# A change to a kernel

A Trainium2 kernel in raw Bass for eight cores. Each change is traced through the code before it is run; then its result is given, and at the end why.

## The inputs

From the reference program:

~~~python
D_MODEL = 2048
BATCH = 4
SEQ = 2048
DEPTH = 1
DEC_BATCH = 32
DEC_SEQ = 4
PAST_LEN = 8192
PAGE_SIZE = 128
HEAD_DIM = 128
HEADS_PER_GROUP = 4
DIL_GROUPS = ((128, 1), (512, 4), (2048, 16))
N_GROUPS = len(DIL_GROUPS)
N_HEADS = N_GROUPS * HEADS_PER_GROUP
ATT_WIDTH = N_HEADS * HEAD_DIM
ATT_OUT = HEADS_PER_GROUP * HEAD_DIM
SPAN = 128
ATT_SCALE = HEAD_DIM ** -0.5
ROT_DIM = HEAD_DIM // 4
ROPE_THETA = 500000.0
D_CONV = D_MODEL // 2
CONV_WIDTH = 31
FFN_HIDDEN = ((8 * D_MODEL + 3 * 256 - 1) // (3 * 256)) * 256
NORM_EPS = 1e-6
LN_EPS = 1e-5
IN_COLS = 2 * D_CONV + 3 * ATT_WIDTH + 2 * D_MODEL
kernel_name = "gated_conformer_dilated_swa_decoder_step"
def setup_inputs(seed: int = 0) -> dict:
    key = jax.random.key(seed)
    ks = iter(jax.random.split(key, 40))
    f32 = jnp.float32
    def nrm(shape, scale):
        return jax.random.normal(next(ks), shape, f32) * scale
    inp = {}
    inp['x_prompt'] = nrm((BATCH, SEQ, D_MODEL), 1.0)
    inp['x_sample'] = nrm((DEC_BATCH, DEC_SEQ, D_MODEL), 1.0)
    inp['state_conv'] = nrm((DEPTH, DEC_BATCH, CONV_WIDTH - 1, D_CONV), 1.0)
    for win, _ in DIL_GROUPS:
        wb = min(win, PAST_LEN)
        inp['cache_k_w%d' % win] = nrm((DEPTH, DEC_BATCH, wb, HEADS_PER_GROUP, HEAD_DIM), 1.0)
        inp['cache_v_w%d' % win] = nrm((DEPTH, DEC_BATCH, wb, HEADS_PER_GROUP, HEAD_DIM), 1.0)
    inp['g_mix'] = 1.0 + nrm((DEPTH, D_MODEL), 0.02)
    inp['w_in'] = nrm((DEPTH, D_MODEL, IN_COLS), D_MODEL ** -0.5)
    inp['b_glu'] = nrm((DEPTH, 2 * D_CONV), 0.02)
    inp['w_dw'] = nrm((DEPTH, CONV_WIDTH, D_CONV), CONV_WIDTH ** -0.5)
    inp['b_dw'] = nrm((DEPTH, D_CONV), 0.02)
    inp['ln_g'] = 1.0 + nrm((DEPTH, D_CONV), 0.02)
    inp['ln_b'] = nrm((DEPTH, D_CONV), 0.02)
    inp['w_pw'] = nrm((DEPTH, D_CONV, D_MODEL), D_CONV ** -0.5)
    inp['b_pw'] = nrm((DEPTH, D_MODEL), 0.02)
    inp['w_o_att'] = nrm((DEPTH, ATT_OUT, D_MODEL), ATT_OUT ** -0.5)
    inp['w_out'] = nrm((DEPTH, D_MODEL, D_MODEL), D_MODEL ** -0.5)
    inp['g_ffn'] = 1.0 + nrm((DEPTH, D_MODEL), 0.02)
    inp['w_gate'] = nrm((DEPTH, D_MODEL, FFN_HIDDEN), D_MODEL ** -0.5)
    inp['w_up'] = nrm((DEPTH, D_MODEL, FFN_HIDDEN), D_MODEL ** -0.5)
    inp['w_down'] = nrm((DEPTH, FFN_HIDDEN, D_MODEL), FFN_HIDDEN ** -0.5)
    inp['g_final'] = 1.0 + nrm((D_MODEL,), 0.02)
    return inp
~~~

## The kernel

This version passes the check below. Parts that the changes do not touch are left out, as marked.

~~~python
import contextlib
import numpy as np
import concourse.bass as bass
import concourse.mybir as mybir
from concourse.bass_utils import run_bass_kernel_spmd
F32 = mybir.dt.float32
BF16 = mybir.dt.bfloat16
AF = mybir.ActivationFunctionType
ALU = mybir.AluOpType
AX = mybir.AxisListType
D = 2048
KC = 16
# ... lines 13 to 30 left out
class Sched:
# ... lines 32 to 40 left out
        self.base = {}
# ... lines 42 to 52 left out
    def sbuf(self, name, off, words, dt=F32):
        assert 0 <= off and off + words <= NWORDS, (name, off, words)
        h = self.nc.alloc_sbuf_tensor_at(self.tag + name, [128, words if dt == F32 else 2 * words], dt,
                                         offset=SB_BASE + 4 * off, align_bytes=4)
        self.base[h.name] = off
        return h[:, :]
# ... lines 59 to 69 left out
        rowb = 1
# ... lines 71 to 73 left out
        p0, off = divmod(ap.offset, row)
# ... lines 75 to 100 left out
    def _wait(self, eng, sem, val):
# ... lines 102 to 107 left out
        self.q[eng].append(lambda e: e.wait_ge(s, val))
# ... lines 109 to 171 left out
    def op(self, eng, fn, *_):
        rec = _Rec()
        fn(rec)
        meth, a, kw = rec.call
        outs, ins = self._aps(rec.call)
        wr = [r for r in map(self.region, outs) if r]
        rd = [r for r in map(self.region, ins) if r]
        for sem, val in self._gather(rd, wr, [], []).items():
            self._wait(eng, sem, val)
        nm = 'p_' + eng
        self.cnt[nm] += 1
        s = self.sems[nm]
        self.q[eng].append(lambda e: getattr(e, meth)(*a, **kw).then_inc(s, 1))
        self._note((nm, self.cnt[nm]), eng, rd, wr, [], [], False)
    def dma(self, queue, out, in_, reads=(), writes=(), after=(), **kw):
        names, idx = self.rings[queue]
# ... lines 188 to 203 left out
        self.q[queue].append(lambda e: e.dma_start(out=out, in_=in_, **kw).then_inc(s, 16))
# ... lines 205 to 210 left out
def emit(nc, flag, second, first):
# ... lines 212 to 219 left out
    with nc.Block() as block:
        @block.tensor
        def _(e):
            both(e, 'pe')
        @block.scalar
        def _(e):
            both(e, 'act')
        @block.vector
        def _(e):
            both(e, 'dve')
        @block.gpsimd
        def _(e):
            both(e, 'pool')
        @block.sync
        def _(e):
            both(e, 'sp')
def v3(ap, a):
    return ap.rearrange("p (a b) -> p a b", a=a)
# ... lines 238 to 258 left out
CW = 232
HB = 1056 + 12288
def emit_role(nc, sems, PS, io, second):
    H = second
    SW = 0 if H else 32
    TOK = 1024 + SW
    HTW = 2048 if H else 1056
# ... lines 266 to 349 stand in the diff
            return
        kind, t = order[i]
# ... lines 352 to 354 left out
        else:
            src = io['xhalo' if kind == 'h' else 'xown']
# ... lines 357 to 365 left out
    lidx = {}
    for i, e_ in enumerate(ring):
        lidx[e_] = i
# ... lines 369 to 371 left out
    def wview(L):
        return v3(W[L % 3], 16)
    def load(L, parts=2, after=()):
# ... lines 375 to 378 left out
        if e_[0] in ('p', 'out'):
            src, c0 = (w_in, e_[1]) if e_[0] == 'p' else (io['w_out'], 512 * e_[1])
# ... lines 381 to 394 left out
    t_ = load(0, parts=4)
# ... lines 396 to 412 left out
    def setup_rest():
        S.op('dve', lambda e: e.tensor_copy(out=mb, in_=mst))
        S.op('dve', lambda e: e.memset(onesb, 1.0))
        for i in range(4):
            S.op('dve', lambda e: e.tensor_copy(out=idr[32 * i:32 * i + 32, :], in_=identf[32 * i:32 * i + 32, 32 * i:32 * i + 32]))
        for a in range(3):
            S.op('pe', lambda e: e.transpose(out=PS[3][:, a * 128:(a + 1) * 128], in_=vraw[:, a, :], identity=identf))
# ... lines 420 to 426 stand in the diff
        S.op('act', lambda e: e.activation(out=s_[2], in_=s_[1], func=AF.Exp, scale=-0.5))
        S.op('dve', lambda e: e.scalar_tensor_tensor(out=dst, in0=src, scalar=s_[2], in1=gbc0[0:np_, :], op0=ALU.mult, op1=ALU.mult))
        for j in range(i + 1, len(order)):
            if xslot[j] == xslot[i]:
                xload(j)
                break
    def T(i, half, bank):
        kind, t = order[i]
        np_ = 32 if kind == 's' else 128
        c0 = SC if kind == 's' else (128 * t if kind == 'h' else OWN + 128 * t)
# ... lines 437 to 443 stand in the diff
        else:
            S.op('dve', lambda e: e.tensor_copy(out=dst, in_=src_))
# ... lines 446 to 454 left out
    def rope(b, tb, dst, np_=128):
        i = rctr[0] % 2
        rctr[0] += 1
        a_, b_ = ra[i][0:np_], rb[i][0:np_]
        ps = PS[b][0:np_, :]
        ps3, d3 = v3(ps, 4), v3(dst, 4)
# ... lines 461 to 469 stand in the diff
        for h in range(4):
            S.op('pe', lambda e: e.transpose(out=bk[:, h * 128:(h + 1) * 128], in_=src[:, h * 128:(h + 1) * 128], identity=identb))
# ... lines 472 to 508 left out
    def q_pass(g, first, slot, pre=nothing):
        L = lidx[('p', O1 + 512 * g)]
        blks = blocks_of(0, H)
        off = len(blks) - 8
# ... lines 513 to 523 left out
    def k_pass(g, first, slot):
        L = lidx[('p', O2 + 512 * g)]
# ... lines 526 to 543 left out
    def v_pass(g, first, slot, mid=nothing):
        L = lidx[('p', O3 + 512 * g)]
# ... lines 546 to 587 left out
        for i, blk in enumerate(blks):
# ... lines 589 to 604 left out
                pv(i - 1)
            slot(i)
# ... lines 607 to 651 stand in the diff
            for a in range(8):
                for g in range(4):
                    S.op('pe', lambda e: e.matmul(PS[4 + hf][32 * g:32 * g + 32, :], lhsT=dgc[i_][:, 4 * a + g, :], rhs=U4[i_][:, g, a + 512 * hf:a + 512 * hf + 512], start=(a == 0), stop=(a == 7)))
            S.op('act', lambda e: e.activation(out=cT[:, n, 512 * hf:512 * hf + 512], in_=PS[4 + hf][:, :], func=AF.Identity, bias=vcol(R_BDW + n)))
    def stat_add(n):
# ... lines 657 to 660 left out
        S.op('dve', lambda e: e.tensor_tensor(out=ysum, in0=cT[:, 0, :] if n == 1 else ysum, in1=cT[:, n, :], op=ALU.add))
        S.op('dve', lambda e: e.tensor_tensor(out=ysq, in0=ysq, in1=sqt, op=ALU.add))
# ... lines 663 to 669 stand in the diff
        else:
            S.dma('sp', bass.AP(io['convs'].tensor, 26 * 1024 + 128 * n, [[30 * 1024, 8], [1024, 4], [1, 128]]), rb_)
    def conv_hist(n):
        c_ = uc[n % 2]
        for a in range(2):
            S.op('pe', lambda e: e.transpose(out=PS[6][:, 128 + 120 * a:248 + 120 * a], in_=straw[0:120, a, 128 * n:128 * n + 128], identity=identf[0:120, 0:120]))
        S.op('act', lambda e: e.copy(out=c_[:, :, 0:30], in_=PS[6][:, 128:368].rearrange("p (s r) -> p s r", r=30)))
        S.op('act', lambda e: e.copy(out=c_[:, :, 30:34], in_=u2[n % 2][:, 320:352].rearrange("p (s j) -> p s j", j=4)))
    def conv_sample(n):
        c_ = uc[n % 2]
# ... lines 680 to 684 left out
    def conv_all(n):
        conv(n)
        if not H:
            conv_sample(n)
        stat_add(n)
    def glu_start():
        S.dma('sp', wtap, io['wtap'])
        if not H:
            S.dma('sp', straw[0:120], io['state'].rearrange("(a p) c -> p a c", p=120))
        for i in range(2):
            S.op('dve', lambda e: e.memset(ubb[i][:, 1054:1056], 0.0))
# ... lines 696 to 701 stand in the diff
        for ph in range(4):
            L = lidx[('glu', ph)]
            wa, wb_ = hview(L, 0), hview(L, 1)
            def mm(ti, n4, which, bank):
                c0, nc_ = TGG[ti]
# ... lines 707 to 709 left out
            def ev(ti, n4, pa, pb_):
                c0, nc_ = TGG[ti]
# ... lines 712 to 715 left out
                dst = u2[n % 2][:, 0:nc_] if ti == 2 else ubb[n % 2][:, U0 + c0:U0 + c0 + nc_]
                S.op('dve', lambda e: e.scalar_tensor_tensor(out=dst, in0=PS[pa][:, 0:nc_], scalar=vcol(R_BGLU + n), in1=sg_, op0=ALU.add, op1=ALU.mult))
                if ti == 2:
                    last = nc_ if H else 320
# ... lines 720 to 731 stand in the diff
            if ph == 0:
                pre(0, 0)
# ... lines 734 to 742 left out
            for ti, n4 in seq:
# ... lines 744 to 751 left out
                ev(ti, n4, pa, pa + 1)
                if (ti, n4) in behind:
# ... lines 754 to 759 stand in the diff
        S.op('pe', lambda e: e.matmul(PS[b + 1][:, 0:w_], lhsT=onesf, rhs=ysq[:, c0:c0 + w_], start=True, stop=True))
    def stat_ev(ci, b):
        c0, w_ = TGN[ci]
        m_, v_, t_ = ysum[:, c0:c0 + w_], ysq[:, c0:c0 + w_], tt[0][:, 0:w_]
# ... lines 764 to 798 stand in the diff
            prot[0] += 1
            ws = [wview(lidx[('p', o_ + 512 * g)]) for o_ in (O1, O2, O3)]
# ... lines 801 to 813 left out
            S.dma('sp', bass.AP(sqd[g].tensor, 0, [[512, 8], [4096, 4], [1, 512]]), sqkv[0:32, :], writes=[('sq', g, 0)])
# ... lines 815 to 821 left out
        have = [False] * 3
        bat, kun = [], []
        for g in range(3):
# ... lines 825 to 828 left out
            for ss, ii in lst:
                bat.append((g, ss, ii))
                kun += [(len(bat) - 1, g, s, i, (s - ss[0]) if g == 0 else (i - ii[0])) for s in ss for i in ii]
# ... lines 832 to 839 stand in the diff
            return t[g][ss[0]].rearrange("(p q) c -> p q c", q=GROUPS[g][1])[:, ii[0]:ii[0] + 2, :]
        def kfetch():
            cur = kun[ks['do']][0] if ks['do'] < len(kun) else len(bat)
            while ks['load'] < len(bat) and ks['load'] <= cur + 2:
                g, ss, ii = bat[ks['load']]
                B_ = Kr[ks['load'] % 3]
                if ss is None:
                    if not have[g]:
                        return
                    S.dma('sp', B_[:, 0, :], bass.AP(sqd[g].tensor, 0, [[512, 32], [0, 4], [1, 512]]), reads=[('sq', g, 0)])
                    S.dma('sp', B_[:, 1, :], bass.AP(sqd[g].tensor, 32 * 512, [[0, 4], [512, 32], [1, 512]]), reads=[('sq', g, 1)])
                else:
# ... lines 852 to 864 stand in the diff
            S.op('act', lambda e: e.activation(out=PnA[:, g, :], in_=SnA[:, g, :], func=AF.Exp, scale=SCALE))
            if g == 0:
# ... lines 867 to 871 left out
            S.op('dve', lambda e: e.tensor_tensor(out=v3(PnX, 4), in0=mkap(PnA[:, g, 0:1], [[1, 4], [0, 32]]), in1=mkap(selT[:, 0:1], [[0, 4], [1, 32]]), op=ALU.mult))
            S.op('dve', lambda e: e.tensor_copy(out=PnXb[:, g, :], in_=PnX))
# ... lines 874 to 880 stand in the diff
                    return
                bi, g, s, i, sub = kun[ks['do']]
# ... lines 883 to 886 left out
                B_ = Kr[bi % 3]
                t_ = uP[ks['do'] % 2]
# ... lines 889 to 892 left out
                else:
                    bk = banks[ks['do'] % len(banks)]
                    r = 4 * s + i
                    S.op('pe', lambda e: e.matmul(PS[bk][:, :], lhsT=mkap(idr[0:96, r:r + 1], [[0, 128]]), rhs=q3[g][0:96, :], start=True, stop=True))
                    S.op('dve', lambda e: e.tensor_tensor(out=t_, in0=PS[bk][:, :], in1=B_[:, sub, :], op=ALU.mult))
# ... lines 898 to 936 stand in the diff
            S.op('dve', lambda e: e.tensor_scalar(out=rds, in0=PS[6][:, 0:128], scalar1=1e-38, scalar2=None, op0=ALU.max))
# ... lines 938 to 952 left out
            S.dma('act', d_, s_)
# ... lines 954 to 1027 stand in the diff
        for g in (1, 2):
            tail = q_pass(g, tail, nothing)
            tail = k_pass(g, tail, nothing)
            tail = v_pass(g, tail, nothing)
    else:
# ... lines 1033 to 1070 left out
        def slot_v(n):
            def f(i):
# ... lines 1073 to 1122 stand in the diff
        w2a, w2b = w2v[jh % 2]
        cs = slice(256 * jh, 256 * (jh + 1))
        S.dma('pool', w2a, io['w_pw'][:, cs].rearrange("(k p) n -> p k n", p=128))
        S.dma('pool', w2b, io['w_o'][:, cs].rearrange("(k p) n -> p k n", p=128))
    def tanhs(it):
        return dly[it % (ND + 1)]
    def gate(it):
        n, (c0, nc_) = its[it]
        wsl = slice((n % 2) * 128, (n % 2) * 128 + 128)
        for i in range(2):
            b = 2 * (it % 2) + i
            wg = hview(lidx[('gate', n // 2)], i)
            for k in range(KC):
                S.op('pe', lambda e: e.matmul(PS[b][:, 0:nc_], lhsT=wg[:, k, wsl], rhs=hT[:, k, OWN + c0:OWN + c0 + nc_], start=(k == 0), stop=(k == KC - 1)))
            S.op('act', lambda e: e.activation(out=tanhs(it)[i][:, 0:nc_], in_=PS[b][:, 0:nc_], func=AF.Tanh, scale=0.5))
        if it % PER == PER - 1:
            done(('gate', it // PER))
    def mix(it):
        n, (c0, nc_) = its[it]
# ... lines 1142 to 1156 left out
    if H:
# ... lines 1158 to 1166 left out
        prompt_norm(2)
        prompt_norm(3)
# ... lines 1169 to 1241 stand in the diff
        S.dma('sp', gbc, io['gb'][row:row + 1, :].partition_broadcast(128))
    def load_gs(row):
# ... lines 1244 to 1278 left out
    def out_sample(p):
        bk = pctr[0] % 6
# ... lines 1281 to 1286 left out
    def T5(t):
        for half_ in range(2):
            bk = psb(6 + half_)
            for c in range(8):
                cc = 8 * half_ + c
                S.op('pe', lambda e: e.transpose(out=bk[:, c * 128:(c + 1) * 128], in_=hb5[t % 2][:, cc * 128:(cc + 1) * 128], identity=identb))
            dst, src_ = hfT[:, 8 * half_:8 * half_ + 8, 128 * t:128 * (t + 1)], v3(bk, 8)
# ... lines 1294 to 1298 left out
        bk = psb(6)
# ... lines 1300 to 1306 left out
        dst = HW[hctr[0] % 8].rearrange("p (k n) -> p k n", k=kc)
# ... lines 1308 to 1339 left out
        c0, nc_ = TGN[ci]
# ... lines 1341 to 1368 left out
        bk = 4 + itd[0] % 4
# ... lines 1370 to 1377 left out
    for i, (n4, ci) in enumerate(order_gu):
# ... lines 1379 to 1388 left out
    for hs in range(NHS):
        last = hs == NHS - 1
# ... lines 1391 to 1432 left out
    S.drain('sp')
    return S
def build_program():
    nc = bass.Bass("TRN2", target_bir_lowering=False)
    def din(name, shape, dt=F32):
        return nc.dram_tensor(name, list(shape), dt, kind="ExternalInput").ap()
    def dout(name, shape):
        return nc.dram_tensor(name, list(shape), F32, kind="ExternalOutput").ap()
    io = {}
# ... lines 1442 to 1445 left out
        io[name] = din(name, shape)
# ... lines 1447 to 1461 left out
    io['dnd'] = nc.dram_tensor("dnd", [4, 1024], F32).ap()
    io['sqd'] = [nc.dram_tensor("sqkv%d" % g, [96, 512], F32).ap() for g in range(3)]
    with contextlib.ExitStack() as st:
        sems = {nm: st.enter_context(nc.semaphore(nm)) for nm in Sched.names()}
        PS = [st.enter_context(nc.psum_tensor("ps%d" % i, [128, 512], F32)) for i in range(8)]
        out = []
        for second in (True, False):
            io['tab'] = [tabs[g][:, 0:64 * len(blocks_of(g, second))] for g in range(3)]
            out.append(emit_role(nc, sems, PS, io, second))
# ... lines 1471 to 1485 left out
    cst = np.zeros((128, CW), np.float32)
# ... lines 1487 to 1505 left out
    b, half = c // 2, c % 2
# ... lines 1507 to 1555 left out
        b, half = c // 2, c % 2
# ... lines 1557 to 1589 left out
~~~

## The check

Each version is built for the chip and then run in the instruction-level simulator with its race detector on. The run must end, and the outputs must be finite and agree with the reference within bounds. A version can fail by a data race, a semaphore race, a deadlock, NaN or inf, wrong values, a read of memory that it has not written, or a refusal by the build. The simulator fills memory that was never written with NaN and refuses most reads of bytes that still belong to an earlier tile.

## Change 1, to the kernel above

~~~diff
--- before.py
+++ after.py
@@ -266,84 +266,86 @@
     OWN = 1024 if H else 0
     SC = 1024
     TGN = [(0, 512), (512, 512)] if H else [(0, 352), (352, 352), (704, 352)]
-    TGG = [(0, 352), (352, 352), (704, 350)] if H else TGN
+    TGG = [(0, 286), (286, 384), (670, 384)] if H else TGN
     NC_ = len(TGN)
     S = Sched(nc, sems, PS, 'b' if H else 'a')
     def psb(i):
         return PS[i][:, :].bitcast(BF16)
-    def af(off, n):
-        return S.sbuf('t%d' % len(S.base), off, n)
-    def ab(off, nw):
-        return S.sbuf('t%d' % len(S.base), off, nw, BF16)
+    def af(off, n, name='t'):
+        return S.sbuf(name, off, n)
+    def ab(off, nw, name='t'):
+        return S.sbuf(name, off, nw, BF16)
     o = 0
-    cst = af(0, CW); o += CW
+    cst = af(0, CW, 'cst'); o += CW
     identf, selT = cst[:, 0:128], cst[:, 128:160]
     smask, mnew = cst[:, 160:168], cst[:, 164:166]
     tabS = cst[:, 168:232]
-    identb = ab(o, 64); o += 64
-    onesf = af(o, 128); o += 128
-    onesb = ab(o, 16); o += 16
-    mb = v3(ab(o, 192), 3); o += 192
-    vecT = af(o, 384); o += 384
-    stats = af(o, 16); o += 16
-    idr = ab(o, 16); o += 16
+    identb = ab(o, 64, 'identb'); o += 64
+    onesf = af(o, 128, 'onesf'); o += 128
+    onesb = ab(o, 16, 'onesb'); o += 16
+    mb = v3(ab(o, 192, 'mb'), 3); o += 192
+    vecT = af(o, 384, 'vecT'); o += 384
+    stats = af(o, 16, 'stats'); o += 16
+    idr = ab(o, 16, 'idr'); o += 16
     assert o <= 1056
     eps_norm, eps_ln = stats[:, 12:13], stats[:, 13:14]
     W0_ = 1056
-    W = [ab(W0_ + 4096 * i, 4096) for i in range(3)]
+    W = [ab(W0_ + 4096 * i, 4096, 'W') for i in range(3)]
     H_ = HB
-    hT = v3(ab(H_, 8 * HTW), 16)
+    hT = v3(ab(H_, 8 * HTW, 'hT'), 16)
     X = H_ + 8448
     P = H_ + (16384 if H else 17152)
     R_BGLU, R_BDW, R_LNG, R_LNB, R_BPW, R_WDW = 16, 32, 40, 48, 56, 128
     def vcol(row):
         return vecT[:, row:row + 1]
     ALN = 12288 if H else 12544
-    cT = v3(ab(P + ALN, 4 * TOK), 8)
+    cT = v3(ab(P + ALN, 4 * TOK, 'cT'), 8)
     OT = ALN + 4 * TOK
-    oT = v3(ab(P + OT, 2 * TOK), 4)
-    num = v3(af(P, 4096), 4)
-    den = af(P + 4096, 1024)
+    oT = v3(ab(P + OT, 2 * TOK, 'oT'), 4)
+    num = v3(af(P, 4096, 'num'), 4)
+    den = af(P + 4096, 1024, 'den')
     o = 5120
     nkb = 16 if H else 8
-    kT = [v3(ab(P + o + 256 * i, 256), 4) for i in range(nkb)]; o += 256 * nkb
-    vb = [ab(P + o + 256 * i, 256) for i in range(3)]; o += 768
-    qb = [ab(P + o + 256 * i, 256) for i in range(2)]; o += 512
-    ra = [v3(af(P + o + 128 * i, 128), 4) for i in range(2)]; o += 256
-    rb = [v3(af(P + o + 128 * i, 128), 4) for i in range(2)]; o += 256
-    pT = [[ab(P + o + 512 * i + 256 * j, 256) for j in range(2)] for i in range(2)]; o += 1024
+    kT = [v3(ab(P + o + 256 * i, 256, 'kT'), 4) for i in range(nkb)]; o += 256 * nkb
+    vb = [ab(P + o + 256 * i, 256, 'vb') for i in range(3)]; o += 768
+    qb = [ab(P + o + 256 * i, 256, 'qb') for i in range(2)]; o += 512
+    ra = [v3(af(P + o + 128 * i, 128, 'ra'), 4) for i in range(2)]; o += 256
+    rb = [v3(af(P + o + 128 * i, 128, 'rb'), 4) for i in range(2)]; o += 256
+    pT = [[ab(P + o + 512 * i + 256 * j, 256, 'pT') for j in range(2)] for i in range(2)]; o += 1024
     ntab = [len(blocks_of(g, H)) for g in range(3)]
     if H:
-        qT = v3(ab(P + 16384, 2048), 4)
+        qT = v3(ab(P + 16384, 2048, 'qT'), 4)
         t0 = P + 18432
-        ost = [af(P + 20800 + 512 * i, 512) for i in range(4)]
+        ost = [af(P + 20800 + 512 * i, 512, 'ost') for i in range(4)]
     else:
-        ost = [af(P + o + 512 * i, 512) for i in range(4)]; o += 2048
+        ost = [af(P + o + 512 * i, 512, 'ost') for i in range(4)]; o += 2048
         assert o <= 12544
         t0 = P + 12544
-        qT = v3(ab(P + OT + 2112, 2048), 4)
+        qT = v3(ab(P + OT + 2112, 2048, 'qT'), 4)
     tab = []
     for g in range(3):
-        tab.append(v3(af(t0, 64 * ntab[g]), ntab[g]))
+        tab.append(v3(af(t0, 64 * ntab[g], 'tab'), ntab[g]))
         t0 += 64 * ntab[g]
     if H:
-        xb = [af(P + f, 2048) for f in (16384, 18432, 4096, 6144)]
-        hb = [ab(P + 8224 + 1024 * i, 1024) for i in range(2)]
-        gbc0 = af(P + 20480, 2048)
-        grow = af(P, 2048)[0:1, :]
-        vraw = v3(af(P + 2048, 384), 3)
-        mst = v3(af(P + 2432, 384), 3)
+        xb = [af(P + f, 2048, 'xb') for f in (16384, 18432, 4096, 6144)]
+        hb = [ab(P + f, 1024, 'hb') for f in (8224, 9248, 12288, 13312)]
+        gbc0 = af(P + 20480, 2048, 'gbc0')
+        grow = af(P, 2048, 'grow')[0:1, :]
+        vraw = v3(af(P + 2048, 384, 'vraw'), 3)
+        mst = v3(af(P + 2432, 384, 'mst'), 3)
         order = [('h', 7)] + [('o', t) for t in range(8)] + [('h', t) for t in range(6, -1, -1)]
         xslot = [i % 4 if i < 9 else (i - 8) % 2 for i in range(16)]
+        hslot = [i % 4 if i < 9 else i % 2 for i in range(16)]
     else:
-        xb = [af(P + f, 2048) for f in (0, 2048, 4096)] + [af(X, 2048)]
-        hb = [ab(X + 2048 + 1024 * i, 1024) for i in range(2)]
-        gbc0 = af(X + 4096, 2048)
-        grow = af(X + 6144, 2048)[0:1, :]
-        vraw = v3(af(P + 8960, 384), 3)
-        mst = v3(af(P + 9344, 384), 3)
+        xb = [af(P + f, 2048, 'xb') for f in (0, 2048, 4096)] + [af(X, 2048, 'xb')]
+        hb = [ab(X + 2048 + 1024 * i, 1024, 'hb') for i in range(2)]
+        gbc0 = af(X + 4096, 2048, 'gbc0')
+        grow = af(X + 6144, 2048, 'grow')[0:1, :]
+        vraw = v3(af(P + 8960, 384, 'vraw'), 3)
+        mst = v3(af(P + 9344, 384, 'mst'), 3)
         order = [('o', t) for t in range(8)] + [('s', 0)]
         xslot = [i % 4 for i in range(9)]
+        hslot = [i % 2 for i in range(9)]
     xtok, wtok = {}, {}
     def xload(i):
         if i >= len(order):
@@ -420,7 +422,7 @@
         S.op('act', lambda e: e.copy(out=vecT, in_=PS[3][:, 0:384]))
     def norm(i):
         np_ = 32 if order[i][0] == 's' else 128
-        src, dst = xb[xslot[i]][0:np_, :], hb[i % 2][0:np_, :]
+        src, dst = xb[xslot[i]][0:np_, :], hb[hslot[i]][0:np_, :]
         s_ = [stats[0:np_, 3 * (i % 2) + j:3 * (i % 2) + j + 1] for j in range(3)]
         S.op('act', lambda e: e.activation(out=dst, in_=src, func=AF.Square, accum_out=s_[0]))
         S.op('act', lambda e: e.activation(out=s_[1], in_=s_[0], func=AF.Ln, scale=1.0 / D, bias=eps_norm[0:np_, :]))
@@ -437,7 +439,7 @@
         bk = psb(bank)
         for c in range(8):
             cc = 8 * half + c
-            S.op('pe', lambda e: e.transpose(out=bk[:, c * 128:c * 128 + np_], in_=hb[i % 2][0:np_, cc * 128:(cc + 1) * 128], identity=identb[0:np_, 0:np_]))
+            S.op('pe', lambda e: e.transpose(out=bk[:, c * 128:c * 128 + np_], in_=hb[hslot[i]][0:np_, cc * 128:(cc + 1) * 128], identity=identb[0:np_, 0:np_]))
         dst, src_ = hT[:, 8 * half:8 * half + 8, c0:c0 + np_], v3(bk, 8)[:, :, 0:np_]
         if half:
             S.op('act', lambda e: e.copy(out=dst, in_=src_))
@@ -461,9 +463,9 @@
         cc = mkap(tb[:, 0:32], [[0, 4], [1, 32]])
         ss = mkap(tb[:, 32:64], [[0, 4], [16, 2], [1, 16]])
         sw = mkap(PS[b][0:np_, 16:32], [[128, 4], [-16, 2], [1, 16]])
-        S.op('act', lambda e: e.copy(out=d3[:, :, 32:128], in_=ps3[:, :, 32:128]))
         S.op('dve', lambda e: e.tensor_tensor(out=a_, in0=ps3[:, :, 0:32], in1=cc, op=ALU.mult))
         S.op('dve', lambda e: e.tensor_tensor(out=mkap(b_[:, 0, 0:1], [[32, 4], [16, 2], [1, 16]]), in0=sw, in1=ss, op=ALU.mult))
+        S.op('act', lambda e: e.copy(out=d3[:, :, 32:128], in_=ps3[:, :, 32:128]))
         S.op('dve', lambda e: e.tensor_tensor(out=d3[:, :, 0:32], in0=a_, in1=b_, op=ALU.add))
     def TT(src, dst):
         bk = psb(3)
@@ -607,45 +609,46 @@
         done(('p', O3 + 512 * g))
         return lambda: pv(n_ - 1)
     if H:
-        ysum, ysq, sqt = af(P, TOK), af(P + 1024, TOK), af(P + 2048, TOK)
-        tt = [af(P + 2048 + 512 * i, 512) for i in range(2)]
-        dgc = [ab(P + 3072 + 512 * i, 512).rearrange("p (q c) -> p q c", c=32) for i in range(2)]
+        ysum, ysq, sqt = af(P, TOK, 'ysum'), af(P + 1024, TOK, 'ysq'), af(P + 2048, TOK, 'sqt')
+        tt = [af(P + 2048 + 1024 * i, 1024, 'tt') for i in range(2)]
+        dgc = [ab(P + 3072 + 512 * i, 512, 'dgc').rearrange("p (q c) -> p q c", c=32) for i in range(2)]
         u4o, rdo = 4096, 5120
-        u2 = [af(P + 10272 + 352 * i, 352) for i in range(2)]
-        ubb = [ab(P + 11008 + 528 * i, 528) for i in range(2)]
-        wtap = v3(af(P + 22528, 256), 8)
-        rowb = [af(P + 22784 + 128 * i, 128) for i in range(2)]
+        u2 = [af(P + 10272 + 384 * i, 384, 'u2') for i in range(2)]
+        ubb = [ab(P + 11040 + 528 * i, 528, 'ubb') for i in range(2)]
+        wtap = v3(af(P + 22528, 256, 'wtap'), 8)
+        rowb = [af(P + 22784 + 128 * i, 128, 'rowb') for i in range(2)]
     else:
         u4o, rdo = 0, 6176
-        straw = v3(af(P + 4128, 2048), 2)
-        ysum, ysq, sqt = af(P + 6176, TOK), af(P + 7232, TOK), af(P + 8288, TOK)
-        tt = [af(P + 8288 + 352 * i, 352) for i in range(2)]
-        dgc = [ab(P + 9344 + 512 * i, 512).rearrange("p (q c) -> p q c", c=32) for i in range(2)]
-        ubb = [ab(P + 10368 + 528 * i, 528) for i in range(2)]
-        cpr = af(P + 11424, 992)
+        straw = v3(af(P + 4128, 2048, 'straw'), 2)
+        ysum, ysq, sqt = af(P + 6176, TOK, 'ysum'), af(P + 7232, TOK, 'ysq'), af(P + 8288, TOK, 'sqt')
+        tt = [af(P + 8288 + 352 * i, 352, 'tt') for i in range(2)]
+        dgc = [ab(P + 9344 + 512 * i, 512, 'dgc').rearrange("p (q c) -> p q c", c=32) for i in range(2)]
+        ubb = [ab(P + 10368 + 528 * i, 528, 'ubb') for i in range(2)]
+        cpr = af(P + 11424, 992, 'cpr')
         u_ = OT + 2112
-        u2 = [af(P + u_ + 352 * i, 352) for i in range(2)]
-        uc = [v3(af(P + u_ + 704 + 272 * i, 272), 8) for i in range(2)]
-        wtap = v3(af(P + u_ + 1248, 256), 8)
-        ysf = af(P + u_ + 1760, 32)
-        rowb = [af(P + u_ + 1504 + 128 * i, 128) for i in range(2)]
-    U4 = [v3(ab(P + u4o + 2064 * i, 2064), 4) for i in range(2)]
-    sg = [af(P + ALN + 2 * TOK + TOK + (TOK // 2) * i, 352) for i in range(2)]
-    rdb = [af(P + rdo + 1024 * i, 1024) for i in range(2)]
+        u2 = [af(P + u_ + 352 * i, 352, 'u2') for i in range(2)]
+        uc = [v3(af(P + u_ + 704 + 272 * i, 272, 'uc'), 8) for i in range(2)]
+        wtap = v3(af(P + u_ + 1248, 256, 'wtap'), 8)
+        ysf = af(P + u_ + 1760, 32, 'ysf')
+        rowb = [af(P + u_ + 1504 + 128 * i, 128, 'rowb') for i in range(2)]
+    U4 = [v3(ab(P + u4o + 2064 * i, 2064, 'U4'), 4) for i in range(2)]
+    sg = [af(P + ALN + 2 * TOK + TOK + (TOK // 2) * i, 384, 'sg') for i in range(2)]
+    rdb = [af(P + f, 1024, 'rdb') for f in ((5120, 6144, 7168, 11264) if H else (ALN, ALN + 1024, ALN + 2048, 8288))]
     def prompt_recip():
         S.op('act', lambda e: e.activation(out=den, in_=den, func=AF.Ln))
         S.op('act', lambda e: e.activation(out=den, in_=den, func=AF.Exp, scale=-1.0))
         for h in range(4):
             S.dma('sp', io['dnd'][h:h + 1, :], den[32 * h:32 * h + 1, :], writes=[('dn', h)])
+        for h in range(4):
+            S.dma('sp', rdb[h], io['dnd'][h:h + 1, :].partition_broadcast(128), reads=[('dn', h)])
     def prompt_norm(h):
-        S.dma('sp', rdb[h % 2], io['dnd'][h:h + 1, :].partition_broadcast(128), reads=[('dn', h)])
-        S.op('dve', lambda e: e.tensor_tensor(out=oT[:, h, 0:1024], in0=rdb[h % 2], in1=num[:, h, :], op=ALU.mult))
+        S.op('dve', lambda e: e.tensor_tensor(out=oT[:, h, 0:1024], in0=rdb[h], in1=num[:, h, :], op=ALU.mult))
     def conv_in(n):
         i_ = n % 2
         S.op('dve', lambda e: e.tensor_tensor(out=dgc[i_], in0=mkap(idr, [[0, 32], [1, 32]]), in1=mkap(wtap[:, n, 0:1], [[1, 32], [0, 32]]), op=ALU.mult))
         for g in range(4):
             for i in range(4):
-                S.dma('sp', U4[i_][32 * i:32 * i + 32, g, :], ubb[i_][32 * g:32 * g + 32, 8 * i:8 * i + 1032])
+                S.dma('act' if n >= 6 and not H and i % 2 else 'sp', U4[i_][32 * i:32 * i + 32, g, :], ubb[i_][32 * g:32 * g + 32, 8 * i:8 * i + 1032])
     def conv(n):
         i_ = n % 2
         for hf in range(2):
@@ -663,7 +666,7 @@
     NR = 30 if H else 32
     def rows_out(n):
         rb_ = rowb[n % 2][0:NR, :]
-        S.op('pe', lambda e: e.transpose(out=PS[6][0:NR, 0:128], in_=u2[n % 2][:, 320:320 + NR], identity=identf))
+        S.op('pe', lambda e: e.transpose(out=PS[6][0:NR, 0:128], in_=u2[n % 2][:, TGG[2][1] - NR:TGG[2][1]], identity=identf))
         S.op('act', lambda e: e.copy(out=rb_, in_=PS[6][0:NR, 0:128]))
         if H:
             S.dma('sp', io['convp'][:, 128 * n:128 * n + 128], rb_)
@@ -696,6 +699,12 @@
             if not H:
                 S.op('dve', lambda e: e.memset(ubb[i][:, 0:30], 0.0))
     gctr = [0]
+    later = []
+    def flush():
+        some = bool(later)
+        while later:
+            later.pop(0)()
+        return some
     def glu(pre, mid, slot, half):
         GC = OWN - 30 if H else 0
         U0 = 0 if H else 30
@@ -720,12 +729,12 @@
                     S.op('act', lambda e: e.copy(out=ubb[n % 2][:, U0 + c0:U0 + c0 + last], in_=u2[n % 2][:, 0:last]))
                     conv_in(n)
                     if not H:
-                        conv_hist(n)
-                    rows_out(n)
-            nmajor = ph == 3 and not H
+                        later.append(lambda: conv_hist(n))
+                    later.append(lambda: rows_out(n))
+            nmajor = ph == 3
             if nmajor:
                 seq = [(ti, n4) for n4 in range(2) for ti in range(3)]
-                before, behind = {}, {(0, 0): 4, (0, 1): 5}
+                before, behind = {(2, 1): 6}, {(0, 0): 4, (0, 1): 5}
             else:
                 seq = [(ti, n4) for ti in range(3) for n4 in range(2)]
                 before, behind = ({(2, 1): 2 * ph - 1}, {(1, 1): 2 * ph - 2}) if ph else ({}, {})
@@ -754,6 +763,7 @@
                     conv_all(behind[(ti, n4)])
                 slot(ph, ti, n4)
             done(('glu', ph))
+            if not H: print('glu',ph,ks,vs)
     def stat_mm(ci, b):
         c0, w_ = TGN[ci]
         S.op('pe', lambda e: e.matmul(PS[b][:, 0:w_], lhsT=onesf, rhs=ysum[:, c0:c0 + w_], start=True, stop=True))
@@ -764,35 +774,36 @@
         S.op('dve', lambda e: e.tensor_scalar(out=m_, in0=PS[b][:, 0:w_], scalar1=1.0 / 1024, scalar2=None, op0=ALU.mult))
         S.op('dve', lambda e: e.tensor_tensor(out=t_, in0=m_, in1=m_, op=ALU.mult))
         S.op('dve', lambda e: e.scalar_tensor_tensor(out=v_, in0=PS[b + 1][:, 0:w_], scalar=1.0 / 1024, in1=t_, op0=ALU.mult, op1=ALU.subtract))
-    def ln_rstd():
-        S.op('act', lambda e: e.activation(out=ysq, in_=ysq, func=AF.Ln, bias=eps_ln))
-        S.op('act', lambda e: e.activation(out=ysq, in_=ysq, func=AF.Exp, scale=-0.5))
+    def ln_rstd(c0=0, w_=TOK):
+        v_ = ysq[:, c0:c0 + w_]
+        S.op('act', lambda e: e.activation(out=v_, in_=v_, func=AF.Ln, bias=eps_ln))
+        S.op('act', lambda e: e.activation(out=v_, in_=v_, func=AF.Exp, scale=-0.5))
     lctr = [0]
+    def ln_unit(n, c0, w_):
+        t_ = tt[lctr[0] % 2][:, 0:w_]
+        lctr[0] += 1
+        y_ = cT[:, n, c0:c0 + w_]
+        S.op('dve', lambda e: e.tensor_tensor(out=t_, in0=y_, in1=ysum[:, c0:c0 + w_], op=ALU.subtract))
+        S.op('dve', lambda e: e.tensor_tensor(out=t_, in0=t_, in1=ysq[:, c0:c0 + w_], op=ALU.mult))
+        return lambda: S.op('act', lambda e: e.activation(out=y_, in_=t_, func=AF.Silu, scale=vcol(R_LNG + n), bias=vcol(R_LNB + n)))
     def ln_apply(ci, ns):
-        c0, w_ = TGN[ci]
         for n in ns:
-            t_ = tt[lctr[0] % 2][:, 0:w_]
-            lctr[0] += 1
-            y_ = cT[:, n, c0:c0 + w_]
-            S.op('dve', lambda e: e.tensor_tensor(out=t_, in0=y_, in1=ysum[:, c0:c0 + w_], op=ALU.subtract))
-            S.op('dve', lambda e: e.tensor_tensor(out=t_, in0=t_, in1=ysq[:, c0:c0 + w_], op=ALU.mult))
-            S.op('act', lambda e: e.activation(out=y_, in_=t_, func=AF.Silu, scale=vcol(R_LNG + n), bias=vcol(R_LNB + n)))
+            ln_unit(n, TGN[ci][0], TGN[ci][1])()
     if not H:
-        Kr = [v3(af(X + 1024 * i, 1024), 2) for i in range(3)]
-        uP = [af(X + 3072 + 512 * i, 512) for i in range(2)]
-        q3 = [ab(X + 4096 + 256 * i, 256) for i in range(3)]
-        qlow = [ab(X + 3584 + 256 * i, 256) for i in range(2)]
-        sqkv = af(X + 4864, 512)
-        Vr = [v3(af(X + 5632 + 1024 * i, 1024), 2) for i in range(2)]
-        Vb = [v3(ab(X + 7680 + 512 * i, 512), 2) for i in range(2)]
+        Kr = [v3(af(X + 1024 * i, 1024, 'Kr'), 2) for i in range(3)]
+        uP = [af(X + 3072 + 512 * i, 512, 'uP') for i in range(2)]
+        q3 = [ab(X + 4096 + 256 * i, 256, 'q3') for i in range(3)]
+        qlow = [ab(X + 3584 + 256 * i, 256, 'qlow') for i in range(2)]
+        sqkv = af(X + 4864, 512, 'sqkv')
+        Vb = [v3(ab(X + 5632 + 512 * i, 512, 'Vb'), 2) for i in range(6)]
         so = P + 20956
-        ScA, PcA = v3(af(so, 384), 3), v3(af(so + 384, 384), 3)
-        PcB = v3(ab(so + 768, 192), 3)
-        SnA, PnA = v3(af(so + 960, 12), 3), v3(af(so + 972, 12), 3)
-        PnX = af(so + 984, 128)
-        PnXb = v3(ab(so + 1112, 192), 3)
-        PcSum, rds = af(so + 1304, 128), af(so + 1432, 128)
-        zb = ab(so + 1560, 64)
+        ScA, PcA = v3(af(so, 384, 'ScA'), 3), v3(af(so + 384, 384, 'PcA'), 3)
+        PcB = v3(ab(so + 768, 192, 'PcB'), 3)
+        SnA, PnA = v3(af(so + 960, 12, 'SnA'), 3), v3(af(so + 972, 12, 'PnA'), 3)
+        PnX = af(so + 984, 128, 'PnX')
+        PnXb = v3(ab(so + 1112, 192, 'PnXb'), 3)
+        PcSum, rds = af(so + 1304, 128, 'PcSum'), af(so + 1432, 128, 'rds')
+        zb = ab(so + 1560, 64, 'zb')
         ck, cv, sqd = io['ck'], io['cv'], io['sqd']
         def snew(g):
             b = prot[0] % 3
@@ -832,8 +843,8 @@
             bat.append((g, None, None))
             kun.append((len(bat) - 1, g, None, None, 0))
         ks = {'load': 0, 'do': 0}
-        vs = {'load': 0, 'cast': 0, 'mm': 0}
-        edone = [False] * 3
+        vs = {'load': 0, 'mm': 0, 'slot': 0}
+        edone = [None] * 3
         def cache_src(t, g, ss, ii):
             if g == 0:
                 return t[0][ss[0]:ss[0] + 2].rearrange("s p c -> p s c")
@@ -852,13 +863,13 @@
                     S.dma('sp', B_, cache_src(ck, g, ss, ii))
                 ks['load'] += 1
         def vfetch():
-            while vs['load'] < len(bat) and vs['load'] <= vs['cast'] + 1 and have[bat[vs['load']][0]]:
+            while vs['load'] < len(bat) and vs['load'] <= vs['mm'] + 5 and have[bat[vs['load']][0]]:
                 g, ss, ii = bat[vs['load']]
-                B_ = Vr[vs['load'] % 2]
+                B_ = Vb[vs['load'] % 6]
                 if ss is None:
-                    S.dma('sp', B_[:, 0, :], bass.AP(sqd[g].tensor, 64 * 512, [[0, 4], [512, 32], [1, 512]]), reads=[('sq', g, 2)])
+                    S.dma('pool', B_[:, 0, :], bass.AP(sqd[g].tensor, 64 * 512, [[0, 4], [512, 32], [1, 512]]), reads=[('sq', g, 2)])
                 else:
-                    S.dma('sp', B_, cache_src(cv, g, ss, ii))
+                    S.dma('pool', B_, cache_src(cv, g, ss, ii))
                 vs['load'] += 1
         def exps(g):
             S.op('act', lambda e: e.activation(out=PcA[:, g, :], in_=ScA[:, g, :], func=AF.Exp, scale=SCALE))
@@ -874,7 +885,7 @@
             S.op('dve', lambda e: e.tensor_tensor(out=PcSum, in0=PcA[:, g, :] if g == 0 else PcSum, in1=PnX, op=ALU.add))
             if g:
                 S.op('dve', lambda e: e.tensor_tensor(out=PcSum, in0=PcSum, in1=PcA[:, g, :], op=ALU.add))
-            edone[g] = True
+            edone[g] = vs['slot']
         def kunits(n, banks):
             for _ in range(n):
                 if ks['do'] >= len(kun):
@@ -898,39 +909,34 @@
                     S.op('dve', lambda e: e.tensor_reduce(out=ScA[:, g, r:r + 97:32], in_=v3(t_, 4), axis=AX.X, op=ALU.add))
                 ks['do'] += 1
                 kfetch()
-        def vunits(n=1):
+        def vunits(n=1, lag=3):
+            vs['slot'] += 1
             for _ in range(n):
-                while vs['mm'] < vs['cast']:
-                    g, ss, ii = bat[vs['mm']]
-                    V_ = Vb[vs['mm'] % 2]
-                    last = vs['mm'] == len(bat) - 1
-                    if vs['mm'] == 0:
-                        S.op('dve', lambda e: e.memset(zb, 0.0))
-                        S.op('pe', lambda e: e.matmul(PS[7][:, 0:128], lhsT=identb, rhs=zb, start=True, stop=False))
-                    for h in range(4):
-                        hs = slice(128 * h, 128 * h + 128)
-                        if ss is None:
-                            S.op('pe', lambda e: e.matmul(PS[7][:, 32 * h:32 * h + 32], lhsT=V_[:, 0, hs], rhs=PnXb[:, g, 32 * h:32 * h + 32], start=False, stop=(last and h == 3)))
-                        elif g == 0:
-                            for a, s in enumerate(ss):
-                                c_ = slice(32 * h + 4 * s, 32 * h + 4 * s + 4)
-                                S.op('pe', lambda e: e.matmul(PS[7][:, c_], lhsT=V_[:, a, hs], rhs=PcB[:, 0, c_], start=False, stop=False))
-                        else:
-                            for a, i in enumerate(ii):
-                                c_ = slice(32 * h + 4 * ss[0] + i, 32 * h + 4 * ss[0] + i + 1)
-                                S.op('pe', lambda e: e.matmul(PS[7][:, c_], lhsT=V_[:, a, hs], rhs=PcB[:, g, c_], start=False, stop=False))
-                    vs['mm'] += 1
-                if vs['cast'] < len(bat) and edone[bat[vs['cast']][0]]:
-                    vfetch()
-                    j = vs['cast']
-                    if j >= vs['load']:
-                        return
-                    if bat[j][1] is None:
-                        S.op('act', lambda e: e.copy(out=Vb[j % 2][:, 0, :], in_=Vr[j % 2][:, 0, :]))
+                if vs['mm'] >= len(bat):
+                    return
+                g, ss, ii = bat[vs['mm']]
+                if edone[g] is None or vs['slot'] < edone[g] + lag:
+                    return
+                vfetch()
+                V_ = Vb[vs['mm'] % 6]
+                last = vs['mm'] == len(bat) - 1
+                if vs['mm'] == 0:
+                    S.op('dve', lambda e: e.memset(zb, 0.0))
+                    S.op('pe', lambda e: e.matmul(PS[7][:, 0:128], lhsT=identb, rhs=zb, start=True, stop=False))
+                for h in range(4):
+                    hs = slice(128 * h, 128 * h + 128)
+                    if ss is None:
+                        S.op('pe', lambda e: e.matmul(PS[7][:, 32 * h:32 * h + 32], lhsT=V_[:, 0, hs], rhs=PnXb[:, g, 32 * h:32 * h + 32], start=False, stop=(last and h == 3)))
+                    elif g == 0:
+                        for a, s in enumerate(ss):
+                            c_ = slice(32 * h + 4 * s, 32 * h + 4 * s + 4)
+                            S.op('pe', lambda e: e.matmul(PS[7][:, c_], lhsT=V_[:, a, hs], rhs=PcB[:, 0, c_], start=False, stop=False))
                     else:
-                        S.op('act', lambda e: e.copy(out=Vb[j % 2], in_=Vr[j % 2]))
-                    vs['cast'] += 1
-                    vfetch()
+                        for a, i in enumerate(ii):
+                            c_ = slice(32 * h + 4 * ss[0] + i, 32 * h + 4 * ss[0] + i + 1)
+                            S.op('pe', lambda e: e.matmul(PS[7][:, c_], lhsT=V_[:, a, hs], rhs=PcB[:, g, c_], start=False, stop=False))
+                vs['mm'] += 1
+                vfetch()
         def sample_out():
             assert vs['mm'] == len(bat)
             S.op('pe', lambda e: e.matmul(PS[6][:, 0:128], lhsT=onesf, rhs=PcSum, start=True, stop=True))
@@ -954,74 +960,76 @@
     if H:
         norm(0)
         norm(1)
-        load(1, after=[xtok[5]])
         T(0, 0, 4)
         T(0, 1, 5)
         norm(2)
         T(1, 0, 6)
         T(1, 1, 7)
-        norm(3)
+        load(1, after=[xtok[6]])
         T(2, 0, 4)
         T(2, 1, 5)
-        setup_rest()
-        T(3, 0, 6)
-        T(3, 1, 7)
-        glu_start()
         halo = [9]
-        def hnorm():
-            if halo[0] < 16:
-                i = halo[0]
+        hold = []
+        def tr(*idx):
+            for i in idx:
+                T(i, 0, 6)
+                T(i, 1, 7)
+        def mid():
+            setup_rest()
+            glu_start()
+            for i in (3, 4, 5):
                 norm(i)
-                T(i, 0, 7)
-                T(i, 1, 7)
-                halo[0] += 1
-        def mid():
-            norm(4)
-            norm(5)
         def pre(ph, ti):
             if ph == 0 and ti == 1:
-                T(4, 0, 6)
-                T(4, 1, 7)
-                norm(6)
-                T(5, 0, 6)
-                T(5, 1, 7)
-                T(6, 0, 6)
-                T(6, 1, 7)
+                tr(3, 4, 5)
+            if ph == 0 and ti == 2:
+                tr(6, 7, 8)
+        def half(ph, ti, n4):
+            if ph == 0 and ti == 1 and n4 == 0:
+                for i in (6, 7, 8):
+                    norm(i)
                 load(2, after=[xtok[9]])
-            if ph == 0 and ti == 2:
-                T(7, 0, 6)
-                T(7, 1, 7)
-                T(8, 0, 6)
-                T(8, 1, 7)
-        def half(ph, ti, n4):
-            if ph == 0 and ti == 1:
-                norm(7 if n4 == 0 else 8)
+            flush()
         def slot(ph, ti, n4):
-            if ph == 0 and ti == 0:
-                pass
-            if ph in (1, 2, 3) and n4 == 0 and ti < 2:
-                hnorm()
-            if ph == 3 and ti == 2 and n4 == 0:
-                hnorm()
-            if ph == 3 and ti == 2 and n4 == 1:
+            if ph in (1, 2) or (ph == 0 and (ti, n4) == (2, 1)):
+                if n4:
+                    if halo[0] < 16:
+                        norm(halo[0])
+                        hold.append(halo[0])
+                        halo[0] += 1
+                elif hold:
+                    tr(hold.pop(0))
+            if (ph, ti, n4) == (3, 0, 0):
+                for i in hold:
+                    tr(i)
+            if (ph, ti, n4) == (3, 1, 1):
                 for g in range(3):
                     tab_load(g)
         glu(pre, mid, slot, half)
         assert halo[0] == 16
+        silu = []
+        def ln_slot(n):
+            if n < 8:
+                f = ln_unit(n, 0, 1024)
+            while silu:
+                silu.pop()()
+            if n < 8:
+                silu.append(f)
         def slot_q0(j):
+            if j == 0:
+                flush()
             if j == 3:
-                conv_all(6)
+                conv_all(7)
             if j == 5:
-                conv_all(7)
-            if j == 7:
                 stat_mm(0, 6)
                 stat_mm(1, 4)
                 stat_ev(0, 6)
                 stat_ev(1, 4)
                 ln_rstd()
+            if j > 5:
+                ln_slot(j - 6)
         def slot_k0(i):
-            if i < 8:
-                ln_apply(i // 4, range(2 * (i % 4), 2 * (i % 4) + 2))
+            ln_slot(i + 2)
         tail = q_pass(0, nothing, slot_q0)
         tail = k_pass(0, tail, slot_k0)
         tail = v_pass(0, tail, nothing)
@@ -1073,50 +1081,64 @@
                 kunits(n, (2,))
                 vunits()
             return f
+        pr = lambda w: print(w, ks, vs, [sum(1 for u in kun if u[1]<=g) for g in range(3)])
         tail = k_pass(0, tail, slot_k(0, (1, 1)))
+        pr('k0')
         tail = v_pass(0, tail, slot_v(1), lambda i: kunits(1, (2,)))
+        pr('v_pass(0')
         tail = q_pass(1, tail, slot_q(1, (1, 2)))
+        pr('q_pass(1')
         tail = k_pass(1, tail, slot_k(1, (1, 2)))
+        pr('k_pass(1')
         tail = v_pass(1, tail, slot_v(1))
+        pr('v_pass(1')
         tail = q_pass(2, tail, slot_q(2, (1, 2)))
+        pr('q_pass(2')
         tail = k_pass(2, tail, slot_k(2, (1, 2)))
+        pr('k_pass(2')
         tail = v_pass(2, tail, slot_v(1))
+        pr('v_pass(2')
         def mid():
             tail()
             prompt_recip()
             glu_start()
         def half(ph, ti, n4):
+            if flush():
+                return
             if (ph, ti, n4) != (0, 1, 0):
                 kunits(1, (6,))
+            if ph >= 2 and n4 == 0:
+                vunits()
         pn = [0]
         def slot(ph, ti, n4):
-            if pn[0] < 4:
-                prompt_norm(pn[0])
-                pn[0] += 1
+            if (ph, ti, n4) in ((0, 1, 1), (0, 2, 0)):
+                for _ in range(3 if n4 else 1):
+                    prompt_norm(pn[0])
+                    pn[0] += 1
             kunits(1 if (ti, n4) in ((0, 0), (1, 0), (2, 1)) else 0, (6,))
             vunits()
         glu(nothing, mid, slot, half)
         assert ks['do'] == len(kun)
     MO = 8192 if H else 8448
-    mixT = v3(ab(P, MO), 16)
+    mixT = v3(ab(P, MO, 'mixT'), 16)
     FW4 = P + MO
     w2o = FW4 if H else FW4 + 1024
     if H:
-        hz = [af(H_ + 1024 * k, 512) for k in range(16)]
+        hz = [af(H_ + 1024 * k, 512, 'hz') for k in range(16)]
         ND = 3
         dly = [(hz[2 * i], hz[2 * i + 1]) for i in range(ND + 1)]
         pwb, t2b = hz[12:14], hz[14:16]
         its = [(n, c) for n in range(16) for c in TGN]
     else:
-        ND = 8
+        ND = 7
         m_o = P + OT + 2112
-        dly = [(af(o_, 352), af(o_ + 352, 352)) for o_ in [X + 704 * i for i in range(8)] + [m_o]]
-        pwb, t2b = [[af(m_o + 704 * j + 352 * i, 352) for i in range(2)] for j in (1, 2)]
+        dly = [(af(o_, 352, 'dly'), af(o_ + 352, 352, 'dly')) for o_ in [X + 704 * i for i in range(8)] + [m_o]]
+        pwb, t2b = [[af(m_o + 704 * j + 352 * i, 352, 'pwb') for i in range(2)] for j in (1, 2)]
         its = [(2 * jh + n, c) for jh in range(8) for c in TGN for n in range(2)]
     NI = len(its)
     PER = NI // 8
     def w2_views(jh):
-        b_ = ab(w2o + 1536 * (jh % 2), 1536)
+        b_ = ab(w2o + 1536 * (jh % 2), 1536, 'b')
         return b_[:, 0:2048].rearrange("p (k n) -> p k n", k=8), b_[:, 2048:3072].rearrange("p (k n) -> p k n", k=4)
     w2v = [w2_views(i) for i in range(2)]
     def w2_load(jh):
@@ -1169,73 +1191,70 @@
     else:
         vunits()
         gate(0)
+        flush()
         vunits()
-        conv_all(6)
+        w2_load(0)
+        w2_load(1)
         gate(1)
+        conv_all(7)
         vunits()
         gate(2)
         vunits()
-        conv_all(7)
-        w2_load(0)
-        w2_load(1)
         gate(3)
-        stat_mm(0, 4)
-        stat_ev(0, 4)
-        stat_mm(1, 4)
-        stat_ev(1, 4)
+        for ci in range(3):
+            stat_mm(ci, 4)
+            stat_ev(ci, 4)
+            ln_rstd(*TGN[ci])
+            if ci == 0:
+                ln_apply(0, range(0, 2))
         vunits()
-        stat_mm(2, 4)
-        stat_ev(2, 4)
-        ln_rstd()
-        ln_apply(0, range(0, 3))
         gate(4)
         vunits()
-        ln_apply(0, range(3, 6))
+        ln_apply(0, range(2, 5))
         gate(5)
-        vunits()
-        ln_apply(0, range(6, 8))
-        gate(6)
-        vunits()
-        ln_apply(1, range(0, 3))
+        print('g5',vs)
         while vs['mm'] < len(bat):
             vunits()
-        gate(7)
+        ln_apply(0, range(5, 8))
+        print('g6',vs)
+        gate(6)
         sample_out()
-        ln_apply(1, range(3, 6))
+        ln_apply(1, range(0, 3))
     for it in range(NI):
         if it + ND < NI:
             gate(it + ND)
         if not H and it == 0:
-            ln_apply(1, range(6, 8))
-            ln_apply(2, range(0, 2))
+            ln_apply(1, range(3, 5))
         if not H and it == 1:
-            ln_apply(2, range(2, 5))
+            ln_apply(1, range(5, 8))
         if not H and it == 2:
-            ln_apply(2, range(5, 8))
+            ln_apply(2, range(0, 4))
+        if not H and it == 3:
+            ln_apply(2, range(4, 8))
         mix(it)
         if it % PER == PER // 2:
             copy_one()
     slots4 = [W0_ + 4096 * (lidx[('out', c)] % 3) for c in range(3)] + [FW4]
-    wo = [wview(lidx[('out', c)]) for c in range(3)] + [v3(ab(FW4, 4096), 16)]
+    wo = [wview(lidx[('out', c)]) for c in range(3)] + [v3(ab(FW4, 4096, 'wo'), 16)]
     S.dma('pool', wo[3], io['w_out'][:, 1536:2048].rearrange("(k p) n -> p k n", p=128))
-    HW = [ab(slots4[i // 2] + 2048 * (i % 2), 2048) for i in range(8)]
-    xacc = [af(H_ + 2048 * t, 2048) for t in range(8)]
+    HW = [ab(slots4[i // 2] + 2048 * (i % 2), 2048, 'HW') for i in range(8)]
+    xacc = [af(H_ + 2048 * t, 2048, 'xacc') for t in range(8)]
     o = P + MO + 4096
-    gbc = af(o, 2048); o += 2048
+    gbc = af(o, 2048, 'gbc'); o += 2048
     AQ = 2 * TOK
-    aq = [ab(o + AQ * i, AQ).rearrange("p (k n) -> p k n", k=4) for i in range(2)]
-    hb5 = [ab(o + AQ + 1024 * i, 1024) for i in range(2)]
+    aq = [ab(o + AQ * i, AQ, 'aq').rearrange("p (k n) -> p k n", k=4) for i in range(2)]
+    hb5 = [ab(o + AQ + 1024 * i, 1024, 'hb5') for i in range(2)]
     o += 2 * AQ
     SG = TGN[0][1]
-    sgb = [af(o + SG * i, SG) for i in range(2)]
+    sgb = [af(o + SG * i, SG, 'sgb') for i in range(2)]
     o += 2 * SG
-    junk = ab(o, 1024); o += 1024
-    stt = af(o, 64); o += 64
+    junk = ab(o, 1024, 'junk'); o += 1024
+    stt = af(o, 64, 'stt'); o += 64
     if not H:
-        bq = af(o, 128); o += 128
-        gs8 = af(o, 512); o += 512
-        xs8 = af(H_ + 16384, 512)
-        hs5 = ab(H_ + 16896, 256)
+        bq = af(o, 128, 'bq'); o += 128
+        gs8 = af(o, 512, 'gs8'); o += 512
+        xs8 = af(H_ + 16384, 512, 'xs8')
+        hs5 = ab(H_ + 16896, 256, 'hs5')
         S.dma('sp', bq, io['bq'])
     hfT = mixT
     def load_gbc(row):
~~~

### Trace

1. Inventory, in diff order.
 - `TGG` for H becomes 286/384/384. `af`/`ab` take a name that may repeat. `hb` for H grows to four, with `hslot`.
 - `norm` and `T` follow `hslot`. `rope` moves its ACT copy.
 - `tt`, `u2`, `ubb`, `sg` and `rdb` get new sizes or places. The `rdb` loads move to `prompt_recip`. Some `conv_in` DMAs go to the act queue.
 - `rows_out` slices by `TGG`. `conv_hist` and `rows_out` go through `later`/`flush`.
 - Phase 3 is n-major for both roles and gains `before {(2, 1): 6}`.
 - `ln_rstd` and `ln_apply` are split. `Vr` goes, and six `Vb` are loaded straight by the pool queue.
 - `vunits` gets a lag. H's norm and LN schedule changes. Prints are added.
 - `ND` becomes 7. The first role's gate prelude is reordered and `w2_load` moves up.

2. Names. Does `S.sbuf('W', ...)` three times spoil `self.base[h.name] = off`? The key is the handle's own name, not the passed string, so a builder that makes names distinct keeps the table right. What the allocator does with a repeated name is not shown, so the question stays open.

3. H widths. 286+384+384 = 1054. GC = 994, so the chunks end at tokens 1280, 1664 and 2048. The first needs order 0..2, transposed before `glu`. The second needs 3..5 (`tr(3, 4, 5)` in pre(0,1)). The third needs 6..8 in pre(0,2). `u2` holds 384 and ends at P+10272+768 = P+11040, where `ubb` starts. `ubb` ends at P+12096. `rows_out` reads 354:384, the last 30 columns. This closes.

4. H `hb` at P+12288 and P+13312 covers cT[0..3]. These serve i = 2, 3, 6, 7, all transposed by pre(0,2). conv(0) first writes cT in phase 1. For i ≥ 9, `hslot` is 0 or 1. Closed.

5. `sg` against early conv(6). sg[0] starts at 3·TOK into cT, which is cT[6] (TOK/2 words each); sg[1] is cT[7]. Phase 3 evictions are numbers 18..23, and after conv_all(6) only (2,1), number 23, remains. If `sg_` alternates with the count, it takes sg[1] and cT[6] survives. The selecting line is left out. U4[0] for n=6 is filled at ev(2,0), before conv(6). conv(4) and conv(5) ran behind (0,0) and (0,1), so the refills do not overtake them.

6. `later`. For n=6, the entry from ev(2,0) is flushed by a `half` of a following step, assuming `half` is called in each step (lines left out). conv_sample(6) comes at (2,1). For n=7, `flush()` follows gate(0) and precedes conv_all(7). The entry lambdas are created inside `ev`, where n is local. Fine.

7. First role's `rdb`. Three sit at ALN..ALN+3072 and sg begins at ALN+3168. The fourth is P+8288..9312, and dgc begins at 9344. prompt_norm(0..2) runs at slot (0,1,1). conv_in(0) at ev (0,2,0) overwrites P+0..2064, which is num[0], num[1] and the head of num[2], all consumed. prompt_norm(3) reads P+3072..4096 before conv_in(1) writes P+2064..4128. Closed by that order.
 For H, rdb[3] starts at P+11264, where w2v ends (8192+3072).

8. Six `Vb`: X+5632+3072 = X+8704, and P = X+8704. dly[0..7] ends at X+5632. The fetch limit `vs['mm'] + 5` keeps batches mm..mm+5 in six slots. The fp32 source into a bf16 tile casts during the DMA; the Trainium skill's DMA page allows a cast only from GpSimd, and the queue is `'pool'`. Legal.

9. ND=7: gate(it+7) writes slot (it+7)%8 while mix(it) reads it%8. These are distinct. Gates 0..6 are in the prelude and gate(7) at it=0.

10. The moved `w2_load`. The new order is gate(0), flush, vunits, `w2_load(0)`, `w2_load(1)`, gate(1), `conv_all(7)`. The old one had both convs before the loads. Which bytes are these?
 - MO = 8448, FW4 = P+8448, w2o = FW4+1024 = P+9472.
 - w2_load(0) writes P+9472..11008, with `w2a` covering P+9472..10496.
 - w2_load(1) writes P+11008..12544.
 - dgc[1] = P+9344+512 = P+9856..10368.
 - cpr = P+11424..12416.

 conv_in(7) filled dgc[1] in the GLU, and conv(7) reads it as `lhsT=dgc[i_][:, 4 * a + g, :]` with i_=1. It is wholly inside w2a(0), and nothing between rewrites it.

11. Does tracking save it? The DMA waits for earlier readers of dgc[1] and conv(7) then waits for the DMA, since `op` gathers by region. The accesses are ordered, so there is no race, but the data is w_pw weights instead of diagonal taps. Block 7 of the prompt convolution is therefore finite and wrong, as are the LN sums.

12. conv_sample(7) runs inside the same conv_all(7). Its body is left out, but `cpr` is 992 = 8·4·31 fp32 words, the size of its tap products, and no printed line uses it elsewhere. If it writes cpr there, it lands after w2_load(1), on w2a(1) (11008..12032) and part of w2b(1) (12032..12416). Slot 1 is not reloaded before the jh=1 mixes. The loaded bf16 weights would become halves of fp32 products. The low half of a full-mantissa product is nearly random bits, and about one in 256 has an all-ones exponent. Over 992·128 words that makes some 500 NaN or inf weights, plus huge ones near 1e38. The jh=1 matmuls in `mix` read them, and mixT feeds every output of those rows through w_out.

13. Remaining places. `ln_rstd(*TGN[ci])` runs after its own stat_ev. tt[0] is shared by stat_ev and ln_unit, and its region is tracked. H's `tt` of 1024 reaches P+4096, over dgc and after conv_all(7) at j=3, with LN from j=6. The prints are harmless, because the one in `glu` is guarded by `if not H` and `ks`, `vs` exist there.

14. Weighing. The overwrite of dgc[1] before conv(7) is certain on every schedule and gives wrong values at least. The overwrite of w2(1) by cpr rests on an unseen body but fits its size, and it yields NaN or inf in the first role's outputs, which a finiteness test meets before any comparison. The forecast is non-finite values, with finite wrong values the close alternative. The repeated names are a smaller open risk.

Verdict before the run: it produces NaN or inf (chance of passing: 4 in 100).

### Result

The version read memory that it had not written, or went out of bounds.

~~~text
RuntimeError: Attempt to read data for sbuf tensor adgc_237 (id: 200) accessed memory that's potentially conflicting with
  - ab_307 (line 55, 
~~~

## Trying a fix

Step 10 found this: `adgc_237` (id 200) is the first role's `dgc`, read by `conv(7)`; `ab_307` is tag `a` plus the `'b'` of `w2_views`, allocated through line 55. The message is cut there. Both loads must follow `conv_all(7)`, which also spares step 12's likely `cpr` overlap.

~~~diff
--- before.py
+++ after.py
@@ -1194,8 +1194,8 @@
         flush()
         vunits()
+        gate(1)
+        conv_all(7)
         w2_load(0)
         w2_load(1)
-        gate(1)
-        conv_all(7)
         vunits()
         gate(2)
~~~

With the loads after `conv_all(7)`, the tracked writes to P+9472..12544 wait for the last readers of `dgc[1]`, `ubb` and likely `cpr`, and still precede every `mix`. The pool queue now waits for that convolution, which needs nothing queued behind the loads, so no cycle appears. The risk left is a hidden fault: the left-out `sg_` choice beside the early `conv_all(6)`, the deferred rows, or the six `Vb` slots. The printed extents close, so passing is likelier. Chance of passing: 77 in 100.

The patched version passed the check.

The run confirms the order `conv_all(7)`, `w2_load(0)`, `w2_load(1)` on the simulator; the patched version was not run on a chip. The patch cures the fault and gives up the loads' lead over `gate(1)` and `conv_all(7)`, though they still precede `gate(2)`. The printed lines show that `w2_load(0)` must follow `conv_all(7)`. They do not show it for `w2_load(1)`, whose slot starts at P+11008, past `dgc[1]`. The reason given for moving that one, `cpr`, is a guess at a left-out body, untested alone.

## Why change 1 failed

The deciding rule is the check's own: most reads, through the old tile, of bytes that another tile has taken over are refused, and `conv(7)`'s read of its taps was one of them.

Before the change, `conv_all(7)` stood ahead of `w2_load(0)`, and that order alone protected the taps.

A chip would be harmed (not run). The code issues the weight load first and never rewrites the taps, so block 7 would be convolved with `w_pw` weights; without a wait between the two it would be a race.

The trace in hindsight. The cause was right, the outcome was not: steps 10 and 11 reach the faulty pair, but the run stopped at the read itself.

Step 14 is false in "a finiteness test meets before any comparison" as the first event. The refused read in `conv(7)` comes earlier than any output test, and the stated check refuses "most reads of bytes that still belong to an earlier tile".

Step 12 rests on the left-out body of `conv_sample` for the write of `cpr` over slot 1. The failing run stopped without settling it. The patched version moves both loads behind `conv_all(7)`, so its pass does not settle it either. Steps 5 and 6 also lean on left-out lines. Step 2's doubt is as good as settled: the handles in the message carry numbered suffixes, `_237` and `_307`, and the patched version passed with the repeated names.

To carry over. When a prefetch is moved ahead of a compute call in a hand-placed memory map, add up its destination range and compare it with every buffer that the call still reads or writes. If the call would read, through its old tile, bytes that the prefetch has already taken over through another tile, expect this checker to stop at most such reads before any value is compared.
